# A change to a kernel

A Trainium2 kernel in raw Bass. Each change is traced through the code before it is run; then its result is given, and at the end why.

## The inputs

From the reference program:

~~~python
D_MODEL = 2048
BATCH = 1
SEQ = 256
DEPTH = 1
DEC_BATCH = 8
DEC_SEQ = 1
PAST_LEN = 2048
PAGE_SIZE = 128
CONV_W = 4
SSD_HEAD_DIM = 64
SSD_INNER = D_MODEL // 2
SSD_HEADS = SSD_INNER // SSD_HEAD_DIM
SSD_GROUPS = 2
SSD_HPG = SSD_HEADS // SSD_GROUPS
SSD_STATE = 128
SSD_CHUNK = 128
SSD_CONV_DIM = SSD_INNER + 2 * SSD_GROUPS * SSD_STATE
GDN_DK = 128
GDN_DV = 128
GDN_VDIM = D_MODEL // 2
GDN_HEADS = GDN_VDIM // GDN_DV
GDN_CHUNK = 64
GDN_CONV_DIM = GDN_HEADS * (2 * GDN_DK + GDN_DV)
D_MIX = SSD_INNER + GDN_VDIM
IN_SPLITS = (SSD_INNER, SSD_CONV_DIM, SSD_HEADS, GDN_CONV_DIM, GDN_HEADS, GDN_HEADS, GDN_VDIM)
IN_DIM = SSD_INNER + SSD_CONV_DIM + SSD_HEADS + GDN_CONV_DIM + 2 * GDN_HEADS + GDN_VDIM
PEER_HEADS = 8
PEER_NKEYS = 128
PEER_EXPERTS = PEER_NKEYS * PEER_NKEYS
PEER_DKEY = 256
PEER_TOPK = 16
PEER_BLOCK = 128
EPS = 1e-6
kernel_name = "hymba_ssd_gdn_peer_adaln_step"
~~~

The reference program's inputs, by name, type and shape:

~~~text
x_prompt: float32 [1, 256, 2048]
x_sample: float32 [8, 1, 2048]
c_prompt: float32 [1, 2048]
c_sample: float32 [8, 2048]
state_ssd: float32 [1, 8, 16, 64, 128]
state_ssd_conv: float32 [1, 8, 3, 1536]
state_gdn: float32 [1, 8, 8, 128, 128]
state_gdn_conv: float32 [1, 8, 3, 3072]
w_ada: float32 [1, 2048, 12288]
b_ada: float32 [1, 12288]
norm1_w: float32 [1, 2048]
norm2_w: float32 [1, 2048]
w_in: float32 [1, 2048, 6688]
ssd_conv_w: float32 [1, 4, 1536]
ssd_conv_b: float32 [1, 1536]
ssd_dt_bias: float32 [1, 16]
ssd_A_log: float32 [1, 16]
ssd_D: float32 [1, 16]
ssd_norm_w: float32 [1, 1024]
gdn_conv_w: float32 [1, 4, 3072]
gdn_dt_bias: float32 [1, 8]
gdn_A_log: float32 [1, 8]
gdn_norm_w: float32 [1, 128]
w_out: float32 [1, 2048, 2048]
peer_w_q: float32 [1, 2048, 2048]
peer_sub_keys: float32 [1, 8, 2, 128, 128]
peer_u: float32 [1, 16384, 2048]
peer_v: float32 [1, 16384, 2048]
final_norm_w: float32 [2048]
~~~

## The kernel

This version passes the check below. Parts that the changes do not touch are left out, as marked.

~~~python
from contextlib import ExitStack
import concourse.bass as bass
from concourse import mybir
ALU = mybir.AluOpType
ACT = mybir.ActivationFunctionType
F32 = mybir.dt.float32
F32R = mybir.dt.float32r
BF16 = mybir.dt.bfloat16
U32 = mybir.dt.uint32
SB = 56280
AX = mybir.AxisListType.X
P = 128
D = 2048
KT = D // P
TP, TS = 256, 8
T = TP + TS
NC = 9
CH = 128
HS, HG = 16, 8
CT = 36
TQ, TK, TV, TX, TB, TC = 0, 8, 16, 24, 32, 34
RAW = 3 + TP + 4 * TS
CV = RAW - 3
# ... lines 24 to 26 left out
TILES = ((TP, TS), (0, P), (P, P))
GT = 8
NG = TP // GT
TG = 32
# ... lines 31 to 38 stand in the diff
T_REST = T_ADA2 + 48
T_Q = T_OUT + N_OUT
T_U = T_Q + N_Q
L_OUT = N_CONV + N_GATE
L_Q = L_OUT + N_OUT
L_E = L_Q + N_Q
# ... lines 45 to 68 left out
class Steps:
    def __init__(self, eng, sem):
        self.eng, self.sem, self.base, self.k = eng, sem, 0, 0
    def mark(self, ins):
        ins.then_inc(self.sem, 1)
        self.k += 1
    def settle(self):
        self.eng.wait_ge(self.sem, self.base + self.k)
    def link(self, ins):
        self.mark(ins)
        self.settle()
# ... lines 80 to 82 left out
    def leave(self, count):
        assert self.k == self.per, (self.k, self.per)
        self.base, self.k = self.out + count * self.per, 0
def build(nc, a, o):
    with ExitStack() as ctx:
        sem_of = {}
        def sem(name):
            name = REUSED[name][0] if name in REUSED else name
            if name not in sem_of:
                sem_of[name] = ctx.enter_context(nc.semaphore(name))
            return sem_of[name]
        def past(name):
            return REUSED[name][1]
        ps = ctx.enter_context(nc.psum_tensor("ps", [P, 8, 512], F32))
        left = [0]
        at = (nc.sbuf_base + 31) // 32 * 32
        placed = [0]
        def view(off, *dims, parts=P, of=F32):
            n = 1
            for d in dims:
                n *= d
            assert off + (n if of is not BF16 else n // 2) <= SB, (off, n)
            placed[0] += 1
            v = nc.alloc_sbuf_tensor_at(f"sb{placed[0]}", [parts, n], of, offset=at + 4 * off, align_bytes=8)[:, :]
            if len(dims) == 2:
                v = v.rearrange("p (a b) -> p a b", b=dims[1])
            elif len(dims) == 3:
                v = v.rearrange("p (a b c) -> p a b c", b=dims[1], c=dims[2])
            elif len(dims) == 4:
                v = v.rearrange("p (a b c d) -> p a b c d", b=dims[1], c=dims[2], d=dims[3])
            return v
# ... lines 114 to 136 left out
        hT = take(KT, T)
        mod = take(96, NC)
# ... lines 139 to 154 left out
        n1w, n2w, fnw, bada = pview(16), pview(16), pview(16), pview(96)
        convw = pview(CT * 4)
        convb, dcol, ynw, onw = pview(CT), pview(8), pview(8), pview(1)
        rbias, ralog = pview(1)[0:32], pview(1)[0:32]
# ... lines 159 to 162 left out
        xT = take(KT, T)
# ... lines 164 to 171 left out
        left[0] = tmp_off
        raw, cac = take(4, RAW), take(4, CV)
        cso, csi = take(CT, 9, 3), take(CT, 8, 3)
        left[0] = zg_off
        wsm = take(KT, 32)
        cT = take(KT, NC)
        xbr, abr, polyr, z1r, z2r = (take(T, parts=32) for _ in range(5))
        rbias2 = take(2, parts=32)
        left[0] = br_off
        whi, whi_f = take_r(2, KT, P)
        wlo, _ = take_r(2, KT, P)
        left[0] = tmp_off + 6700
        sgr = take(T, parts=32)
        smp = take(24, parts=32)
# ... lines 186 to 193 left out
        spr, dAr = take(T, parts=32), take(T, parts=32)
        csr = take(TP, parts=32)
        hTl = view(hT_off, KT, T, of=F32R)
# ... lines 197 to 203 stand in the diff
        assert left[0] <= SB, left[0]
        left[0] = hT_off
        xdt, xwf = take(2, 1024), take(2, 1024)
        left[0] = tmp_off
# ... lines 208 to 213 left out
        left[0] = hT_off
        kf, vf, kb, Dm, LT, QK, Tm, Tt = (take(4, 128) for _ in range(8))
        left[0] = tmp_off
# ... lines 217 to 220 left out
        left[0] = tail_off + 1280
# ... lines 222 to 226 left out
        left[0] = hT_off
        gst1 = take(32, 128)
        assert left[0] <= hT_off + KT * T
        left[0] = tmp_off
# ... lines 231 to 237 left out
        left[0] = tmp_off
# ... lines 239 to 248 left out
        left[0] = Aoh_off
# ... lines 250 to 256 left out
        hs = view(Boh_off, D, parts=TS)
        x1t = view(hT_off, 2, D)
        stage = view(xT_off, 128, TG)
        left[0] = cv_off
# ... lines 261 to 282 left out
        left[0] = sqb_off
# ... lines 284 to 291 left out
        left[0] = cand_off
# ... lines 293 to 298 left out
        left[0] = sk_off
# ... lines 300 to 315 left out
        def _(sp):
            landed = [sem(f"w_landed{s}") for s in range(SLOTS)]
            gemm_done = sem("gemm_done")
            lo_ready = sem("lo_ready")
            sp.dma_start(cT, a["condT"]).then_inc(sem("ld_cond"), 16)
            def tiles(src, free, n0, count, t0=0, first=0):
                with sp.Fori(first, count // SLOTS) as i:
                    for s in range(SLOTS):
                        sp.wait_ge(free, i * SLOTS + (n0 + s - SLOTS + 1))
                        sp.dma_start(wring[:, s, :, :], src[i * SLOTS + (t0 + s)]).then_inc(landed[s], 16)
            def four(src, free, n0, t0=0):
                for s in range(SLOTS):
                    sp.wait_ge(free, n0 + s - SLOTS + 1)
                    sp.dma_start(wring[:, s, :, :], src[t0 + s]).then_inc(landed[s], 16)
            for s in range(SLOTS):
                sp.dma_start(wring[:, s, :, :], a["w_ada"][s]).then_inc(landed[s], 16)
                if s == 0:
                    sp.dma_start(cst, a["consts"]).then_inc(sem("ld_const"), 16)
                    sp.dma_start(par, a["params"]).then_inc(sem("ld_par"), 16)
                if s == 1:
                    sp.dma_start(xT, a["xT"]).then_inc(sem("ld_x"), 16)
# ... lines 337 to 347 stand in the diff
            v_rows = a["peer_v"].rearrange("(a b) d -> b a d", b=P)
            def expert(n, src, at):
                sp.wait_ge(lo_ready, n - SLOTS + 1)
                sp.dma_start(wring[:, at % SLOTS, :, :].rearrange("p k n -> p (k n)"), src).then_inc(landed[at % SLOTS], 16)
# ... lines 352 to 356 left out
            for u in range(NE + 3):
# ... lines 358 to 366 left out
                if u == S_ROWS + 5:
                    sp.wait_ge(sem("hs_ready"), 4)
                    sp.dma_start(a["hs_dram"], hs[0:TS]).then_inc(sem("hs_stored"), 16)
# ... lines 370 to 397 left out
            for tb in range(2):
                for half in range(2):
                    sp.wait_ge(sem("y_ready"), 2 * tb + half + 1 + past("y_ready"))
                    sp.dma_start(o["y_p"][tb * P:(tb + 1) * P, half * (D // 2):(half + 1) * (D // 2)],
                                 x2[:, tb, half * (D // 2):(half + 1) * (D // 2)]).then_inc(sem("y_stored"), 16)
# ... lines 403 to 405 left out
        def _(pe):
            landed = [sem(f"w_landed{s}") for s in range(SLOTS)]
            gemm_done = sem("gemm_done")
            sq_n = [0]
            norms = [0]
            def mm(out, l, r, start=True, stop=True):
# ... lines 412 to 420 stand in the diff
                for k in range(KT):
                    last = mm(out, wlo[:, b, k, :], high[:, k, :], False, k == KT - 1)
                last.then_inc(gemm_done, 1)
# ... lines 424 to 436 left out
            def ada_part(s):
                for j in range(4):
                    last = pe.matmul(ps[32 * j:32 * j + 32, 6, :], sT[:, 4 * s + j, :],
                                     wring[:, s, :, :].rearrange("p (k c) n -> p k (c n)", k=4)[:, j, :],
                                     start=s == 0, stop=s == SLOTS - 1, tile_position=(0, 32 * j))
                last.then_inc(gemm_done, 1)
            def ada_turn(n, col):
                pe.wait_ge(sem("ada_sb"), n)
                for j in range(4):
                    last = mm(ps[:, 7, bass.ds(col + j * NC, NC)], adasb[:, j * P:(j + 1) * P], sel)
                last.then_inc(sem("ada_ps"), 1)
            def ada_first(first, last):
                with pe.Fori(first, last) as i:
                    for s in range(SLOTS):
                        pe.wait_ge(landed[s], i * 16 + 16)
                        ada_part(s)
                    ada_turn(i + 1, i * (SLOTS * NC))
# ... lines 454 to 466 stand in the diff
            pe.wait_ge(sem("raw_ready"), 3 * (N_CONV + SLOTS))
            with pe.Fori(0, N_GATE // SLOTS) as i:
                for s in range(SLOTS):
                    pe.wait_ge(sem("zg_ready"), i * SLOTS + s + 1)
                    tile(ps[:, s, 0:T], s % 2, i * SLOTS + (N_CONV + s), h1h, hTl)
                    pe.wait_ge(sem("norm_sqrt"), i * SLOTS + (s + 1))
                    pe.wait_ge(sem("sq_ready"), i * SLOTS + (KT + s + 1))
                    mm(ps[:, 4 + (s + 1) % 2, 0:T], ones, sqb[:, s, :]).then_inc(sem("sq_used"), 1)
            norms[0] += N_GATE
            sq_n[0] += N_GATE
            pe.wait_ge(sem("small_rows"), 1)
# ... lines 478 to 486 left out
            pe.wait_ge(sem("zg_ready"), N_GATE + SLOTS)
            pe.wait_ge(sem("cv_ready"), 2 * CT + 8)
# ... lines 489 to 539 left out
            pe.wait_ge(sem("y_evac"), 24)
            for j in range(4):
                tr(ps[0:8, 0, j * 128:(j + 1) * 128], cv[:, TB + j, TP:T]).then_inc(sem("bc_ps"), 1)
            def ada(i, j):
# ... lines 544 to 550 stand in the diff
            pe.wait_ge(sem("hso_ready"), 2)
            with pe.Fori(0, 4) as i:
                pe.wait_ge(sem("kf_ready"), i * 2 + 2)
                pe.wait_ge(sem("kb_ready"), i + 1)
# ... lines 555 to 574 left out
                for l in range(1, LV):
# ... lines 576 to 588 left out
                    for p in range(4):
                        last = mm(ps[:, 1, p * 128:(p + 1) * 128], Xb[:, p, :], Tt[:, p, :])
                    last.then_inc(sem("tt_ps"), 1)
                    if l % 2:
                        ada(i, (0, 3, 0, 6, 0, 9)[l])
                pe.wait_ge(sem("t_ready"), i * (2 * LV) + 2 * LV)
                pe.wait_ge(sem("rv_ready"), i * 2 + 1)
                for h in range(2):
# ... lines 597 to 603 stand in the diff
                last.then_inc(sem("s_ps"), 1)
                for h in range(2):
                    mm(ps[:, 5, (2 * h) * 128:(2 * h + 1) * 128], VN[:, 2 * h, :], QK[:, 2 * h, :])
                pe.wait_ge(sem("s_ready"), i + 1)
                for h in range(2):
                    last = mm(ps[:, 0, 256 + h * 128:256 + (h + 1) * 128], kf[:, 2 * h + 1, :], S1[:, h, :])
# ... lines 610 to 615 left out
                for h in range(2):
                    out = ps[:, 5, (2 * h + 1) * 128:(2 * h + 2) * 128]
                    mm(out, S1[:, h, :], qg[:, h, :], True, False)
                    last = mm(out, VN[:, 2 * h + 1, :], QK[:, 2 * h + 1, :], False, True)
                last.then_inc(sem("o_ps"), 1)
                for h in range(2):
                    last = mm(ps[:, 1, h * 128:(h + 1) * 128], kd[:, 2 * h + 1, :], VN[:, 2 * h + 1, :])
                last.then_inc(sem("s_ps"), 1)
            def ada_rest(g):
# ... lines 625 to 631 stand in the diff
            norm(4)
            pe.wait_ge(sem("qkp_ready"), 1)
            mm(ps[:, 1, 0:64], ones, qkp).then_inc(sem("qk_ps"), 1)
            pe.wait_ge(sem("kq_ready"), 1)
            pe.wait_ge(sem("ld_gst"), 128)
            for j in range(64):
                if j == 32:
                    ada_rest(1)
                last = mm(ps[:, 2, 2 * j:2 * j + 2], gst[j // 32][:, j % 32, :], kq[:, j, :])
            last.then_inc(sem("skq_ps"), 1)
            pe.wait_ge(sem("vns_ready"), 1)
            tr(ps[0:64, 3, 0:128], vn).then_inc(sem("vrow_ps"), 1)
# ... lines 644 to 650 stand in the diff
                    pe.wait_ge(sem("x1_done"), i * SLOTS + s + 1)
                    tile(ps[:, s, 0:T], s % 2, i * SLOTS + (L_OUT + s), mixh, mixl)
            norm(KT)
            def scores(i, s):
                pe.wait_ge(sem("q_staged"), i * SLOTS + s + 1)
                pe.wait_ge(sem("score_used"), i * SLOTS + s + 1)
                for half in range(2):
# ... lines 658 to 661 left out
            pe.sem_inc(sem("score_ps"), SLOTS)
            pe.wait_ge(sem("ld_sk"), 16)
            pe.wait_ge(sem("norm_sqrt"), norms[0])
            pe.wait_ge(sem("hl_ready"), 8)
# ... lines 666 to 672 left out
            def u_tile(u):
                n, b = L_E + u, u % 2
                pe.wait_ge(sem("hi_ready"), n + 1)
                if u < 2:
                    pe.wait_ge(sem("q_ready"), N_Q + SLOTS)
# ... lines 678 to 682 left out
                pe.wait_ge(sem("lo_ready"), n + 1)
# ... lines 684 to 801 left out
                        pe.wait_ge(sem("lo_ready"), n + 1)
# ... lines 803 to 812 left out
                    pe.wait_ge(sem("lo_ready"), n + 1)
# ... lines 814 to 822 left out
        def _(act):
            gemm_done = sem("gemm_done")
# ... lines 825 to 833 left out
            def root(scale, bias, bank=4):
# ... lines 835 to 837 left out
                if k >= 2:
                    act.wait_ge(sem("norm_free"), k - 1)
# ... lines 840 to 846 left out
            act.sem_inc(sem("raw_ready"), 3 * SLOTS)
            act.sem_inc(sem("zg_ready"), SLOTS)
            act.sem_inc(sem("q_ready"), SLOTS)
            act.sem_inc(sem("cv_ready"), 8)
            act.sem_inc(sem("gdn_free"), 1)
            act.wait_ge(sem("ld_cond"), 16)
            act.wait_ge(sem("s_zero"), 1)
            act.activation(sT[:, :, 0:NC], cT, ACT.Silu).then_inc(sem("cond_ready"), 1)
            def ada_first(first, last):
                with act.Fori(first, last) as i:
                    act.wait_ge(gemm_done, i * SLOTS + SLOTS)
                    act.copy(adasb, ps[:, 6, :]).then_inc(sem("ada_sb"), 1)
            ada_first(0, 4)
            act.wait_ge(sem("ld_const"), 16)
            act.wait_ge(sem("ld_x"), 16)
# ... lines 862 to 876 stand in the diff
                act.wait_ge(sem(f"w_landed{slot}"), lands)
                act.copy(whi[:, slot % 2], wring[:, slot]).then_inc(sem("hi_ready"), 1)
            def high_h(k, dst):
                for j in range(0, KT, 4):
                    act.wait_ge(sem("h_ready"), 4 * k + j // 4 + 1)
                    act.copy(dst[:, j:j + 4, :], hT[:, j:j + 4, :]).then_inc(sem("hth_ready"), 1)
# ... lines 883 to 890 stand in the diff
                    act.wait_ge(gemm_done, i * SLOTS + (T_CONV + s + 1))
                    act.copy(raw[:, s, 3:3 + TP], ps[:, s, 0:TP]).then_inc(sem("raw_ready"), 1)
                    act.copy(samp[:, :, 3], ps[:, s, TP:T]).then_inc(sem("raw_ready"), 1)
                    act.copy(samp[:, :, 0:3], csi[:, i * SLOTS + s, :, :]).then_inc(sem("raw_ready"), 1)
                    act.wait_ge(sem("raw_ready"), i * (3 * SLOTS) + 3 * (SLOTS + s + 1))
                    act.copy(cso[:, i * SLOTS + s, 0, :], raw[:, s, TP:TP + 3]).then_inc(sem("cso_ready"), 1)
                    act.copy(cso[:, i * SLOTS + s, 1:9, :], samp[:, :, 1:4]).then_inc(sem("cso_ready"), 1)
                    high_after(i, s, T_CONV)
                    act.wait_ge(sem("conv_done"), i * SLOTS + s + 1)
                    act.activation(cv[:, i * SLOTS + s, 0:TP], cac[:, s, 0:TP], ACT.Silu,
                                   bias=convb[:, bass.ds(i * SLOTS + s, 1)]).then_inc(sem("cv_ready"), 1)
                    act.activation(cv[:, i * SLOTS + s, TP:T],
                                   cac[:, s, 3 + TP:3 + TP + 29:4],
                                   ACT.Silu, bias=convb[:, bass.ds(i * SLOTS + s, 1)]).then_inc(sem("cv_ready"), 1)
            def gates(i, scale, bias, more=True):
                for s in range(SLOTS):
                    act.wait_ge(sem("sq_used"), i * SLOTS + (KT + s - 3))
                    act.activation(sqb[:, s, :], cv[:, i * SLOTS + s, :], ACT.Square).then_inc(sem("sq_ready"), 1)
                    act.wait_ge(gemm_done, i * SLOTS + (T_GATE + s + 1))
# ... lines 910 to 914 left out
                    act.wait_ge(sem("norm_free"), i * SLOTS + (s + 1))
                    act.activation(nrm[:, (s + 1) % 2, :], ps[:, 4 + (s + 1) % 2, 0:T], ACT.Sqrt, scale=scale,
                                   bias=bias).then_inc(sem("norm_sqrt"), 1)
            act.wait_ge(sem("cv_ready"), 2 * CT + 8)
# ... lines 919 to 925 left out
            act.wait_ge(sem("dA_ready"), 1)
            act.activation(smp[:, 0:8], dAr[:, TP:T], ACT.Exp).then_inc(sem("smp_exp"), 1)
            act.wait_ge(sem("w_sub"), 1)
            act.wait_ge(sem("cso_stored"), 16)
            act.activation(Wt, Wt, ACT.Exp).then_inc(sem("w_exp"), 1)
            act.activation(LE1, BR[:, 0:24, TP - 1], ACT.Exp).then_inc(sem("w_exp"), 1)
            act.activation(nbe, cst2[:, 1, 16:24], ACT.Exp).then_inc(sem("w_exp"), 1)
            act.wait_ge(sem("bt_ps"), 1)
            act.copy(Bt.rearrange("p c n -> p (c n)"), ps[:, 7, :]).then_inc(sem("bt_ready"), 1)
            act.wait_ge(sem("m_sub"), 1)
            act.activation(Mb, Mb, ACT.Exp).then_inc(sem("m_exp"), 1)
            act.wait_ge(sem("h1_ps"), 1)
            act.copy(h1T.rearrange("p (g n) -> p g n", g=2), ps[:, 0:2, :]).then_inc(sem("h1_ready"), 1)
# ... lines 939 to 943 left out
            act.activation(Mb, Mb, ACT.Exp).then_inc(sem("m_exp"), 1)
            act.wait_ge(sem("m_used"), 1)
            act.activation(Mb, BR[:, 0:HS, CH:TP], ACT.Exp).then_inc(sem("m_exp"), 1)
            act.wait_ge(sem("y_ps"), 16)
            act.wait_ge(sem("hf_ps"), 1)
            act.wait_ge(sem("norm_free"), 17)
            act.wait_ge(sem("bc_ps"), 4)
            act.copy(bcs[0:8], ps[0:8, 0, :]).then_inc(sem("bcs_ready"), 1)
            with act.Fori(0, 4) as i:
                act.wait_ge(sem("gdn_free"), i + 1)
                kt = cv[:, bass.ds(i * 2 + TK, 2), 0:TP]
                vt = cv[:, bass.ds(i * 2 + TV, 2), 0:TP]
                act.copy(kf.rearrange("p (h c) t -> p h (c t)", h=2), kt).then_inc(sem("kf_ready"), 1)
                act.copy(vf.rearrange("p (h c) t -> p h (c t)", h=2), vt).then_inc(sem("kf_ready"), 1)
                act.wait_ge(sem("dm_sub"), i + 1)
                act.activation(Dm, Dm, ACT.Exp).then_inc(sem("dm_exp"), 1)
                act.activation(qg, BR[:, bass.ds(i * 2 + 16, 2), CH:TP], ACT.Exp).then_inc(sem("qg_exp"), 1)
# ... lines 961 to 967 stand in the diff
                    if l > 1:
                        act.wait_ge(sem("tt_ps"), i * (LV - 1) + (l - 1))
                    act.copy(Xb.rearrange("p a t -> p (a t)"), ps[:, 0, :]).then_inc(sem("x_ready"), 1)
# ... lines 971 to 978 left out
                act.copy(S1.rearrange("p h t -> p (h t)"), ps[:, 1, 0:256]).then_inc(sem("s_ready"), 1)
                act.wait_ge(sem("vn_ps"), i * 2 + 2)
                act.copy(vn4[:, :, 1, :], ps[:, 0, 0:256].rearrange("p (h t) -> p h t", h=2)
# ... lines 982 to 988 stand in the diff
            for g in range(2):
                squares([cv[:, TX + 4 * g + j, :] for j in range(4)])
                root(1.0 / 512, epsc[:, 0:1])
            ada_rest(1)
            act.wait_ge(sem("vrow_ps"), 1)
            act.copy(vrow, ps[0:64, 3, 0:128]).then_inc(sem("vrow_ready"), 1)
            act.wait_ge(sem("o_ready"), 1)
            for h in range(HG):
                squares([cv[:, TQ + h, :]])
                if h % 4:
# ... lines 999 to 1005 stand in the diff
            act.copy(mixh[:, 8:16], cv[:, TQ:TQ + 8, :]).then_inc(sem("mixh_ready"), 1)
            def high_next(i, s, t0):
                high((s + 1) % SLOTS, i * 16 + (t0 // SLOTS * 16 + 16 + 16 * ((s + 1) // SLOTS)),
                     i * SLOTS + (t0 + s))
            high(0, T_OUT // SLOTS * 16 + 16, None)
            with act.Fori(0, N_OUT // SLOTS) as i:
                for s in range(SLOTS):
                    high_next(i, s, T_OUT)
            act.wait_ge(sem("x1_done"), N_OUT + SLOTS)
# ... lines 1015 to 1018 left out
            with act.Fori(0, N_Q // SLOTS) as i:
                for s in range(SLOTS):
                    high_next(i, s, T_Q)
                    act.wait_ge(gemm_done, i * SLOTS + (T_Q + s + 1))
                    act.wait_ge(sem("score_ps"), i * SLOTS + s + 1)
                    act.copy(qst[:, s, :], ps[:, s, 0:TP]).then_inc(sem("q_staged"), 1)
                    act.copy(qTs[:, bass.ds(i * SLOTS + s, 1), :], ps[:, s:s + 1, TP:T]).then_inc(sem("q_ready"), 1)
            def spread(t):
                act.wait_ge(sem("cv_sub"), t + 1)
                c = cvv if t else cvv_s[0:64]
                act.activation(c, c, ACT.Exp).then_inc(sem("cv_exp"), 1)
            def finish(t):
                t0, n = TILES[t]
                act.wait_ge(sem("tk_ps"), t + 1)
                for j, v in enumerate((i1T, i2T, gT)):
                    act.copy(v[:, t0:t0 + n], ps[:, 7, j * 128:j * 128 + n]).then_inc(sem("tk_ready"), 1)
            def sample_rows(r):
                act.wait_ge(sem("hs_ps"), r + 1 + past("hs_ps"))
                act.copy(hs[:, r * 512:(r + 1) * 512], ps[0:TS, 6, :]).then_inc(sem("hs_ready"), 1)
            def x1_turn(r):
                act.wait_ge(sem("x1t_ps"), r + 1 + past("x1t_ps"))
                act.copy(x1t[:, r // 4, (r % 4) * 512:(r % 4 + 1) * 512], ps[:, 6, :]).then_inc(sem("x1t_ready"), 1)
            def gate_copy(g):
# ... lines 1042 to 1047 left out
                for h in range(2):
                    t0 = g % 4 * GT + 4 * h
                    act.copy(stage[:, :, t0:t0 + 4].rearrange("p a t -> p t a"),
                             ps[:, 2 + 2 * (g % 2) + h, :].rearrange("p (t a) -> p t a", t=4)).then_inc(sem("g_copied"), 1)
            def half(u):
# ... lines 1053 to 1116 left out
        def _(dve):
            gemm_done = sem("gemm_done")
            st = Steps(dve, sem("dve_steps"))
            norms = [0]
            link = st.link
            def tt(out, x, y, op):
                return dve.tensor_tensor(out, x, y, op)
            def ts(out, x, s1, s2, op0, op1=ALU.bypass):
                return dve.tensor_scalar(out, x, s1, s2, op0, op1)
            def stt(out, x, s, y, op0, op1):
                return dve.scalar_tensor_tensor(out=out, in0=x, scalar=s, in1=y, op0=op0, op1=op1)
            def inv_root():
                k = norms[0]
                norms[0] += 1
                dve.wait_ge(sem("norm_sqrt"), k + 1)
                link(dve.reciprocal(nrm[:, k % 2, :], nrm[:, k % 2, :]))
                return nrm[:, k % 2, :]
            def over(v, n, at=1):
                return v.unsqueeze(at).broadcast_to(list(v.shape[:at]) + [n] + list(v.shape[at:]))
            dve.memset(sT[:, :, NC:32], 0.0).then_inc(sem("s_zero"), 1)
            dve.sem_inc(sem("x1_done"), SLOTS)
            dve.memset(raw[:, :, 0:3], 0.0).then_inc(sem("raw_zero"), 1)
            dve.wait_ge(sem("ld_par"), 16)
            dve.wait_ge(sem("ld_const"), 16)
            def modulated(w, sh, sc, k, piece=None):
                link(stt(mod[:, sc:sc + KT, :], mod[:, sc:sc + KT, :], 1.0, over(w, NC, 2), ALU.add, ALU.mult))
                r = inv_root()
                for g in range(0, KT, 4):
                    link(tt(hT[:, g:g + 4], xT[:, g:g + 4], over(r, 4), ALU.mult))
                    for j in range(g, g + 4):
                        st.mark(ts(hT[:, j, 0:TP], hT[:, j, 0:TP], mod[:, sc + j, 0:1], mod[:, sh + j, 0:1],
                                   ALU.mult, ALU.add))
                    hs = hT[:, g:g + 4, TP:T]
                    link(tt(hs, hs, mod[:, sc + g:sc + g + 4, 1:NC], ALU.mult))
                    tt(hs, hs, mod[:, sh + g:sh + g + 4, 1:NC], ALU.add).then_inc(sem("h_ready"), 1)
                    if g and piece:
                        piece(g - 4)
                if piece:
# ... lines 1155 to 1207 stand in the diff
                        low(i * SLOTS + (N_CONV + s + 2), (s + 2) % SLOTS)
                    r = nrm[:, (s + 1) % 2, :]
                    dve.wait_ge(sem("norm_sqrt"), i * SLOTS + (s + 2))
                    link(dve.reciprocal(r, r))
                    v = cv[:, bass.ds(i * SLOTS + s, 1), :]
                    tt(v, v, over(r, 1), ALU.mult).then_inc(sem("norm_free"), 1)
# ... lines 1214 to 1233 left out
            dve.sem_inc(sem("xdt_ready"), 1)
# ... lines 1235 to 1287 left out
            dve.wait_ge(sem("norm_free"), 17)
            with dve.Fori(0, 4) as i:
# ... lines 1290 to 1334 left out
                for l in range(1, LV):
# ... lines 1336 to 1342 left out
                    if l == LV - 1:
                        dve.engine_nop().then_inc(sem("t_ready"), 1)
# ... lines 1345 to 1347 left out
                for h in range(2):
                    last = stt(Rv[:, 2 * h + 1, :], ps[:, 0, 256 + h * 128:256 + (h + 1) * 128],
                               nbe[:, bass.ds(i * 2 + h, 1)], Rv[:, 2 * h + 1, :], ALU.mult, ALU.add)
                    if h == 0:
                        st.mark(last)
                last.then_inc(sem("rv_ready"), 1)
                dve.wait_ge(sem("o_ps"), i + 1)
# ... lines 1355 to 1364 stand in the diff
                    last = stt(S2[:, h, :], S1[:, h, :], LE1[:, bass.ds(i * 2 + (16 + h), 1)],
                               ps[:, 1, h * 128:(h + 1) * 128], ALU.mult, ALU.add)
                    if h == 0:
                        st.mark(last)
                last.then_inc(sem("gdn_free"), 1)
            st.leave(4)
# ... lines 1371 to 1375 left out
            dve.sem_inc(sem("ygate_ready"), 1)
# ... lines 1377 to 1381 left out
            dve.sem_inc(sem("qkp_ready"), 1)
# ... lines 1383 to 1385 left out
            dve.sem_inc(sem("kq_ready"), 1)
            for g in range(2):
# ... lines 1388 to 1394 left out
                last.then_inc(sem("norm_free"), 1)
            dve.wait_ge(sem("norm_free"), norms[0])
            dve.sem_inc(sem("mix_ready"), 1)
# ... lines 1398 to 1405 left out
            dve.sem_inc(sem("vns_ready"), 1)
            link(tt(eight(ksm), skq[:, :, :, 1], eg, ALU.mult))
            link(tt(vsm, vn, ps[:, 1, 0:64], ALU.mult))
            link(tt(qs, eight(ksm), eight(vsm), ALU.add))
            dve.sem_inc(sem("o_ready"), 1)
            for h in range(HG):
                r = inv_root()
                v = cv[:, TQ + h, :]
                stt(v, v, onw[:, 0:1], r, ALU.mult, ALU.mult).then_inc(sem("norm_free"), 1)
# ... lines 1415 to 1429 stand in the diff
                    st.enter(i, 2 * SLOTS)
                    for s in range(SLOTS):
                        n = i * SLOTS + (8 * half + s)
                        low(i * SLOTS + (L_OUT + 8 * half + s + 1), (s + 1) % SLOTS)
                        dve.wait_ge(gemm_done, i * SLOTS + (T_OUT + 8 * half + s + 1))
                        st.mark(stt(xT[:, n, 0:TP], ps[:, s, 0:TP], mod[:, n + G1, 0:1], xT[:, n, 0:TP],
                                    ALU.mult, ALU.add))
                        link(tt(gtmp[:, s, :], ps[:, s, TP:T], mod[:, n + G1, 1:NC], ALU.mult))
                        tt(xT[:, n, TP:T], xT[:, n, TP:T], gtmp[:, s, :], ALU.add).then_inc(sem("x1_done"), 1)
                        if s == 0:
                            dve.wait_ge(sem("ld_gvb"), i * 16 + (32 * half + 16))
                        for p in range(4):
                            pair = gst[half][:, i * 16 + (4 * s + p), :]
                            stt(pair, gvb[:, 4 * s + p, :],
                                cv[:, i * 2 + (TK + 4 * half + s // 2), TP + (4 * s + p) % 8:TP + (4 * s + p) % 8 + 1],
                                pair, ALU.mult, ALU.add).then_inc(sem("gst_ready"), 1)
                st.leave(2)
            dve.wait_ge(sem("x1_done"), N_OUT + SLOTS)
# ... lines 1448 to 1571 left out
            def one_hots(g):
                b, t0 = g % 2, g * GT
# ... lines 1574 to 1739 left out
            def tt(out, x, y, op):
                return pool.tensor_tensor(out, x, y, op)
            def over(v, n, at=1):
                return v.unsqueeze(at).broadcast_to(list(v.shape[:at]) + [n] + list(v.shape[at:]))
# ... lines 1744 to 1753 left out
            pool.wait_ge(sem("cv_ready"), 2 * CT + 8)
# ... lines 1755 to 1932 left out
~~~

## The check

Each version is built for the chip and then run in the instruction-level simulator with its race detector on. The run must end, and the outputs must be finite and agree with the reference within bounds. A version can fail by a data race, a semaphore race, a deadlock, NaN or inf, wrong values, a read of memory that it has not written, or a refusal by the build. The simulator fills memory that was never written with NaN and refuses most reads of bytes that still belong to an earlier tile.

## Change 1, to the kernel above

~~~diff
--- before.py
+++ after.py
@@ -31,8 +31,10 @@
 NE = 128
 GDN_STEPS = 12
 SLOTS = 4
-N_ADA1, N_CONV, N_GATE, N_ADA2, N_OUT, N_Q = 32, CT, 16, 64, 16, 16
-T_CONV = N_ADA1
+N_ADA1, N_CONV, N_GATE, N_OUT, N_Q = 32, CT, 16, 16, 16
+N_FIRST = N_ADA1 + SLOTS
+N_ADA2 = 96 - N_FIRST
+T_CONV = N_FIRST
 T_GATE = T_CONV + N_CONV
 T_ADA2 = T_GATE + N_GATE
 T_OUT = T_ADA2 + N_ADA2
@@ -197,7 +199,7 @@
         mixl = view(left[0], KT, T, of=F32R)
         tail_off = left[0]
         SR = view(left[0], 32, 3, TS)
-        adasb = view(left[0] + 768, 512)
+        adasb = view(SB - 560, 512)
         h1h, h1h_f = take_r(KT, T)
         mixh = view(zg_off, KT, T, of=F32R)
         mixh_f = mixh.bitcast(F32)
@@ -337,11 +339,11 @@
                 if s == 2:
                     sp.dma_start(wsm, a["w_small"]).then_inc(sem("ld_wsm"), 16)
                     sp.dma_start(csi, a["conv_state"]).then_inc(sem("ld_csi"), 16)
-            tiles(a["w_ada"], gemm_done, 0, N_ADA1, first=1)
+            tiles(a["w_ada"], gemm_done, 0, N_FIRST, first=1)
             four(a["w_in"], gemm_done, T_CONV)
             tiles(a["w_in"], lo_ready, 0, N_CONV + N_GATE, first=1)
-            four(a["w_ada"], lo_ready, L_OUT, t0=N_ADA1)
-            tiles(a["w_ada"], gemm_done, T_ADA2, N_ADA2, t0=N_ADA1, first=1)
+            four(a["w_ada"], lo_ready, L_OUT, t0=N_FIRST)
+            tiles(a["w_ada"], gemm_done, T_ADA2, N_ADA2, t0=N_FIRST, first=1)
             four(a["w_out"], gemm_done, T_OUT)
             tiles(a["w_out"], lo_ready, L_OUT, N_OUT, first=1)
             tiles(a["w_q"], lo_ready, L_Q, N_Q)
@@ -412,9 +414,11 @@
                 return pe.matmul(out, l, r, start=start, stop=stop)
             def tr(out, in_):
                 return pe.transpose(out, in_, ident[0:in_.shape[0], 0:in_.shape[0]])
-            def tile(out, b, n, high, low):
+            def tile(out, b, n, high, low, groups=None):
                 pe.wait_ge(sem("hi_ready"), n + 1)
                 for k in range(KT):
+                    if groups is not None and k % 4 == 0:
+                        pe.wait_ge(sem("hl_ready"), groups + k // 4 + 1)
                     mm(out, whi[:, b, k, :], high[:, k, :], k == 0, False)
                     mm(out, whi[:, b, k, :], low[:, k, :], False, False)
                 pe.wait_ge(sem("lo_ready"), n + 1)
@@ -454,13 +458,19 @@
             ada_first(0, 4)
             norm(KT)
             ada_first(4, N_ADA1 // SLOTS)
-            pe.wait_ge(sem("h_ready"), 4)
             pe.wait_ge(sem("ld_wsm"), 16)
-            for k in range(KT):
-                last = mm(ps[0:32, 6, 0:T], wsm[:, k, :], hT[:, k, :], k == 0, k == KT - 1)
+            for g in range(SLOTS):
+                pe.wait_ge(landed[g], N_ADA1 // SLOTS * 16 + 16)
+                ada_part(g)
+                pe.wait_ge(sem("h_ready"), g + 1)
+                for k in range(4 * g, 4 * g + 4):
+                    last = mm(ps[0:32, 5, 0:T], wsm[:, k, :], hT[:, k, :], k == 0, k == KT - 1)
             last.then_inc(sem("small_done"), 1)
-            pe.wait_ge(sem("hl_ready"), 4)
-            with pe.Fori(0, N_CONV // SLOTS) as i:
+            ada_turn(N_FIRST // SLOTS, N_ADA1 * NC)
+            for s in range(SLOTS):
+                pe.wait_ge(sem("raw_ready"), 3 * (s + 1))
+                tile(ps[:, s, 0:T], s % 2, s, h1h, hTl, groups=None if s else 0)
+            with pe.Fori(1, N_CONV // SLOTS) as i:
                 for s in range(SLOTS):
                     pe.wait_ge(sem("raw_ready"), i * (3 * SLOTS) + 3 * (s + 1))
                     tile(ps[:, s, 0:T], s % 2, i * SLOTS + s, h1h, hTl)
@@ -544,7 +554,7 @@
                 s, n = j % SLOTS, j // SLOTS
                 pe.wait_ge(landed[s], i * 48 + (T_ADA2 // SLOTS * 16 + 16 * n + 16))
                 if s == 0 and n:
-                    ada_turn(i * 3 + (N_ADA1 // SLOTS + n), (n - 1) * (SLOTS * NC))
+                    ada_turn(i * 3 + (N_FIRST // SLOTS + n), (n - 1) * (SLOTS * NC))
                 ada_part(s)
             pe.wait_ge(sem("bcs_ready"), 1)
             pe.wait_ge(sem("y_evac"), 24)
@@ -597,7 +607,7 @@
                     last = mm(ps[:, 0, h * 128:(h + 1) * 128], Tt[:, 2 * h, :], Rv[:, 2 * h, :])
                 last.then_inc(sem("vn_ps"), 1)
                 ada(i, 11)
-                ada_turn(i * 3 + (N_ADA1 // SLOTS + 3), 2 * SLOTS * NC)
+                ada_turn(i * 3 + (N_FIRST // SLOTS + 3), 2 * SLOTS * NC)
                 pe.wait_ge(sem("vn_ready"), i * 2 + 1)
                 for h in range(2):
                     last = mm(ps[:, 1, h * 128:(h + 1) * 128], kd[:, 2 * h, :], VN[:, 2 * h, :])
@@ -625,7 +635,7 @@
                 for s in range(SLOTS):
                     pe.wait_ge(landed[s], 16 * (T_REST // SLOTS + g + 1))
                     ada_part(s)
-                ada_turn((T_REST - T_ADA2 + N_ADA1) // SLOTS + g + 1, g * SLOTS * NC)
+                ada_turn((T_REST - T_ADA2 + N_FIRST) // SLOTS + g + 1, g * SLOTS * NC)
             pe.wait_ge(sem("gdn_free"), 5)
             ada_rest(0)
             norm(4)
@@ -644,7 +654,8 @@
             for half in range(2):
                 for h in range(4):
                     norm(1)
-                ada_rest(2 + half)
+                if half:
+                    ada_rest(2)
             pe.wait_ge(sem("mixl_ready"), 2)
             with pe.Fori(0, N_OUT // SLOTS) as i:
                 for s in range(SLOTS):
@@ -862,15 +873,6 @@
             squares([xT[:, k, :] for k in range(KT)])
             root(1.0 / D, epsc[:, 0:1])
             ada_first(4, N_ADA1 // SLOTS)
-            act.wait_ge(sem("small_done"), 1)
-            act.wait_ge(sem("abs_ready"), 1)
-            act.activation(sgr, ps[0:32, 6, 0:T], ACT.Sigmoid).then_inc(sem("sg_ready"), 1)
-            act.wait_ge(sem("ld_par"), 16)
-            act.activation(rbias2[:, 0:1], ralog, ACT.Exp).then_inc(sem("sg_ready"), 1)
-            act.wait_ge(sem("abs_ready"), 1)
-            act.activation(abr, abr, ACT.Exp, scale=-1.0).then_inc(sem("exp_ready"), 1)
-            act.wait_ge(sem("ld_csi"), 16)
-            act.wait_ge(sem("raw_zero"), 1)
             def high(slot, lands, done):
                 if done is not None:
                     act.wait_ge(gemm_done, done)
@@ -883,8 +885,20 @@
             def high_after(i, s, t0):
                 high((s + 2) % SLOTS, i * 16 + (t0 // SLOTS * 16 + 16 + 16 * ((s + 2) // SLOTS)), None)
             high_h(0, h1h)
+            act.wait_ge(gemm_done, N_FIRST)
+            act.wait_ge(sem("ada_ps"), N_ADA1 // SLOTS)
+            act.copy(adasb, ps[:, 6, :]).then_inc(sem("ada_sb"), 1)
             for s in range(2):
                 high(s, T_CONV // SLOTS * 16 + 16, None)
+            act.wait_ge(sem("small_done"), 1)
+            act.wait_ge(sem("abs_ready"), 1)
+            act.activation(sgr, ps[0:32, 5, 0:T], ACT.Sigmoid).then_inc(sem("sg_ready"), 1)
+            act.wait_ge(sem("ld_par"), 16)
+            act.activation(rbias2[:, 0:1], ralog, ACT.Exp).then_inc(sem("sg_ready"), 1)
+            act.wait_ge(sem("abs_ready"), 1)
+            act.activation(abr, abr, ACT.Exp, scale=-1.0).then_inc(sem("exp_ready"), 1)
+            act.wait_ge(sem("ld_csi"), 16)
+            act.wait_ge(sem("raw_zero"), 1)
             with act.Fori(0, N_CONV // SLOTS) as i:
                 for s in range(SLOTS):
                     samp = raw[:, s, 3 + TP:RAW].rearrange("p (b w) -> p b w", w=4)
@@ -961,7 +975,7 @@
                 def ada_copy(n):
                     act.wait_ge(gemm_done, i * 12 + (T_ADA2 + 4 * n))
                     if n > 1:
-                        act.wait_ge(sem("ada_ps"), i * 3 + (N_ADA1 // SLOTS + n - 1))
+                        act.wait_ge(sem("ada_ps"), i * 3 + (N_FIRST // SLOTS + n - 1))
                     act.copy(adasb, ps[:, 6, :]).then_inc(sem("ada_sb"), 1)
                 for l in range(1, LV):
                     act.wait_ge(sem("x_ps"), i * LV + (l + 1))
@@ -982,7 +996,7 @@
                          ).then_inc(sem("vn_ready"), 1)
             def ada_rest(g):
                 act.wait_ge(gemm_done, T_REST + SLOTS * (g + 1))
-                act.wait_ge(sem("ada_ps"), (T_REST - T_ADA2 + N_ADA1) // SLOTS + g)
+                act.wait_ge(sem("ada_ps"), (T_REST - T_ADA2 + N_FIRST) // SLOTS + g)
                 act.copy(adasb, ps[:, 6, :]).then_inc(sem("ada_sb"), 1)
             ada_rest(0)
             act.wait_ge(sem("ygate_ready"), 1)
@@ -999,7 +1013,8 @@
                     root(1.0 / P, epsc[:, 0:1])
                 if h % 4 == 3:
                     root(1.0 / P, epsc[:, 0:1])
-                    ada_rest(2 + h // 4)
+                if h == 7:
+                    ada_rest(2)
             act.wait_ge(sem("mix_ready"), 1)
             act.copy(mixh[:, 0:8], cv[:, TX:TX + 8, :]).then_inc(sem("mixh_ready"), 1)
             act.wait_ge(sem("mix_ready"), 2)
@@ -1155,53 +1170,82 @@
                     piece(KT - 4)
                 dve.wait_ge(sem("h_ready"), 4 * k + 4)
                 dve.engine_nop().then_inc(sem("norm_free"), 1)
+            r = inv_root()
+            for g in range(0, KT, 4):
+                st.mark(tt(hT[:, g:g + 4], xT[:, g:g + 4], over(r, 4), ALU.mult))
+            st.settle()
+            dve.engine_nop().then_inc(sem("norm_free"), 1)
             dve.wait_ge(sem("ada_ps"), N_ADA1 // SLOTS)
             link(tt(mod[:, 0:32, :], ps[:, 7, 0:32 * NC].rearrange("p (n c) -> p n c", c=NC),
                     over(bada[:, 0:32], NC, 2), ALU.add))
-            modulated(n1w, 0, 16, 0)
-            dve.wait_ge(sem("small_done"), 1)
-            link(ts(xbr, ps[0:32, 6, 0:T], rbias, None, ALU.add))
-            stt(abr, xbr, -1.0, xbr, ALU.mult, ALU.max).then_inc(sem("abs_ready"), 1)
-            dve.wait_ge(sem("exp_ready"), 1)
-            link(ts(z1r, abr, 2.0, None, ALU.add))
-            link(dve.reciprocal(z1r, z1r))
-            link(tt(z1r, z1r, abr, ALU.mult))
-            link(tt(z2r, z1r, z1r, ALU.mult))
-            link(ts(polyr, z2r, 1.0 / 17, None, ALU.mult))
-            for c in (15, 13, 11, 9, 7, 5, 3):
-                link(stt(polyr, polyr, 1.0 / c, z2r, ALU.add, ALU.mult))
-            link(stt(polyr, polyr, 1.0, z1r, ALU.add, ALU.mult))
-            link(ts(polyr, polyr, 2.0, None, ALU.mult))
-            link(stt(spr, xbr, 0.0, polyr, ALU.max, ALU.add))
-            dve.wait_ge(sem("sg_ready"), 2)
-            link(ts(dAr, spr, rbias2[:, 0:1], -1.0, ALU.mult, ALU.mult))
-            link(dve.tensor_copy(smp[:, 8:16], spr[:, TP:T]))
-            dve.tensor_copy(smp[:, 16:24], sgr[:, TP:T]).then_inc(sem("small_rows"), 1)
-            dve.wait_ge(sem("small_rows"), 1)
-            dve.sem_inc(sem("dA_ready"), 1)
+            link(stt(mod[:, 16:32, :], mod[:, 16:32, :], 1.0, over(n1w, NC, 2), ALU.add, ALU.mult))
+            st.mark(tt(hT[:, :, TP:T], hT[:, :, TP:T], mod[:, 16:32, 1:NC], ALU.mult))
+            for g in range(0, KT, 4):
+                for j in range(g, g + 4):
+                    st.mark(ts(hT[:, j, 0:TP], hT[:, j, 0:TP], mod[:, 16 + j, 0:1], mod[:, j, 0:1], ALU.mult, ALU.add))
+                st.settle()
+                hs = hT[:, g:g + 4, TP:T]
+                tt(hs, hs, mod[:, g:g + 4, 1:NC], ALU.add).then_inc(sem("h_ready"), 1)
             def low(n, slot):
                 dve.wait_ge(sem("hi_ready"), n + 1)
                 tt(wlo[:, slot % 2], wring[:, slot], whi_f[:, slot % 2], ALU.subtract).then_inc(sem("lo_ready"), 1)
             def low_h(k, high, to, j):
                 dve.wait_ge(sem("hth_ready"), 4 * k + j // 4 + 1)
                 tt(to[:, j:j + 4, :], hT[:, j:j + 4, :], high[:, j:j + 4, :], ALU.subtract).then_inc(sem("hl_ready"), 1)
+            dve.wait_ge(sem("small_done"), 1)
+            link(ts(xbr, ps[0:32, 5, 0:T], rbias, None, ALU.add))
+            stt(abr, xbr, -1.0, xbr, ALU.mult, ALU.max).then_inc(sem("abs_ready"), 1)
             for j in range(0, KT, 4):
                 low_h(0, h1h_f, hTl, j)
             low(0, 0)
             low(1, 1)
-            with dve.Fori(0, N_CONV // SLOTS) as i:
+            def softplus(part):
+                if part == 0:
+                    dve.wait_ge(sem("exp_ready"), 1)
+                    link(ts(z1r, abr, 2.0, None, ALU.add))
+                    link(dve.reciprocal(z1r, z1r))
+                elif part == 1:
+                    link(tt(z1r, z1r, abr, ALU.mult))
+                    link(tt(z2r, z1r, z1r, ALU.mult))
+                    link(ts(polyr, z2r, 1.0 / 17, None, ALU.mult))
+                    for c in (15, 13):
+                        link(stt(polyr, polyr, 1.0 / c, z2r, ALU.add, ALU.mult))
+                elif part == 2:
+                    for c in (11, 9, 7, 5, 3):
+                        link(stt(polyr, polyr, 1.0 / c, z2r, ALU.add, ALU.mult))
+                else:
+                    link(stt(polyr, polyr, 1.0, z1r, ALU.add, ALU.mult))
+                    link(ts(polyr, polyr, 2.0, None, ALU.mult))
+                    link(stt(spr, xbr, 0.0, polyr, ALU.max, ALU.add))
+                    dve.wait_ge(sem("sg_ready"), 2)
+                    link(ts(dAr, spr, rbias2[:, 0:1], -1.0, ALU.mult, ALU.mult))
+                    link(dve.tensor_copy(smp[:, 8:16], spr[:, TP:T]))
+                    dve.tensor_copy(smp[:, 16:24], sgr[:, TP:T]).then_inc(sem("small_rows"), 1)
+                    dve.wait_ge(sem("small_rows"), 1)
+                    dve.sem_inc(sem("dA_ready"), 1)
+            def convolve(i, s):
+                w = lambda j: convw[:, bass.ds(i * (4 * SLOTS) + (4 * s + j), 1)]
+                dve.wait_ge(sem("raw_ready"), i * (3 * SLOTS) + 3 * (SLOTS + s + 1))
+                dve.wait_ge(sem("cv_ready"), i * (2 * SLOTS) + 2 * (s + 1))
+                link(ts(cac[:, s, :], raw[:, s, 0:CV], w(0), None, ALU.mult))
+                for j in (1, 2):
+                    link(stt(cac[:, s, :], raw[:, s, j:j + CV], w(j), cac[:, s, :], ALU.mult, ALU.add))
+                stt(cac[:, s, :], raw[:, s, 3:3 + CV], w(3), cac[:, s, :], ALU.mult, ALU.add
+                    ).then_inc(sem("conv_done"), 1)
+                low(i * SLOTS + (s + 2), (s + 2) % SLOTS)
+            softplus(0)
+            for s in range(SLOTS):
+                convolve(0, s)
+                if s < 3:
+                    softplus(s + 1)
+            dve.wait_ge(sem("ada_ps"), N_FIRST // SLOTS)
+            link(tt(mod[:, N_ADA1:N_FIRST, :], ps[:, 7, N_ADA1 * NC:N_FIRST * NC].rearrange("p (n c) -> p n c", c=NC),
+                    over(bada[:, N_ADA1:N_FIRST], NC, 2), ALU.add))
+            with dve.Fori(0, N_CONV // SLOTS - 1) as i:
                 st.enter(i, 3 * SLOTS)
                 for s in range(SLOTS):
-                    w = lambda j: convw[:, bass.ds(i * (4 * SLOTS) + (4 * s + j), 1)]
-                    dve.wait_ge(sem("raw_ready"), i * (3 * SLOTS) + 3 * (SLOTS + s + 1))
-                    dve.wait_ge(sem("cv_ready"), i * (2 * SLOTS) + 2 * (s + 1))
-                    link(ts(cac[:, s, :], raw[:, s, 0:CV], w(0), None, ALU.mult))
-                    for j in (1, 2):
-                        link(stt(cac[:, s, :], raw[:, s, j:j + CV], w(j), cac[:, s, :], ALU.mult, ALU.add))
-                    stt(cac[:, s, :], raw[:, s, 3:3 + CV], w(3), cac[:, s, :], ALU.mult, ALU.add
-                        ).then_inc(sem("conv_done"), 1)
-                    low(i * SLOTS + (s + 2), (s + 2) % SLOTS)
-            st.leave(N_CONV // SLOTS)
+                    convolve(i + 1, s)
+            st.leave(N_CONV // SLOTS - 1)
             def gates(i, more=True):
                 for s in range(SLOTS):
                     if s < 2 or more:
@@ -1355,10 +1399,10 @@
                 link(dve.tensor_copy(cv[:, bass.ds(i * 2 + TQ, 2), 0:TP],
                                      ps[:, 5, :].rearrange("p (h t) -> p h t", h=2)))
                 sample_sum(1)
-                dve.wait_ge(sem("ada_ps"), i * 3 + (N_ADA1 // SLOTS + 3))
-                st.mark(tt(mod[:, bass.ds(i * 12 + 32, 12), :],
+                dve.wait_ge(sem("ada_ps"), i * 3 + (N_FIRST // SLOTS + 3))
+                st.mark(tt(mod[:, bass.ds(i * 12 + N_FIRST, 12), :],
                            ps[:, 7, 0:12 * NC].rearrange("p (n c) -> p n c", c=NC),
-                           over(bada[:, bass.ds(i * 12 + 32, 12)], NC, 2), ALU.add))
+                           over(bada[:, bass.ds(i * 12 + N_FIRST, 12)], NC, 2), ALU.add))
                 dve.wait_ge(sem("s_ps"), i * 2 + 2)
                 dve.wait_ge(sem("s2_free"), i + 1)
                 for h in range(2):
@@ -1415,15 +1459,15 @@
             dve.wait_ge(sem("norm_free"), norms[0])
             tt(cv[:, TQ:TQ + 8, :], cv[:, TQ:TQ + 8, :], zg[:, 8:16, :], ALU.mult).then_inc(sem("mix_ready"), 1)
             dve.wait_ge(sem("gst_scaled"), 2)
-            dve.wait_ge(sem("ada_ps"), (N_ADA1 + N_ADA2) // SLOTS)
+            dve.wait_ge(sem("ada_ps"), (N_FIRST + N_ADA2) // SLOTS)
             for j, t in enumerate((TX, TQ)):
                 dve.wait_ge(sem("mixh_ready"), j + 1)
                 tt(mixl[:, 8 * j:8 * j + 8], cv[:, t:t + 8, :], mixh_f[:, 8 * j:8 * j + 8], ALU.subtract
                    ).then_inc(sem("mixl_ready"), 1)
             low(L_OUT, 0)
-            dve.wait_ge(sem("ada_ps"), (N_ADA1 + N_ADA2) // SLOTS)
-            link(tt(mod[:, 80:96, :], ps[:, 7, 0:16 * NC].rearrange("p (n c) -> p n c", c=NC),
-                    over(bada[:, 80:96], NC, 2), ALU.add))
+            dve.wait_ge(sem("ada_ps"), (N_FIRST + N_ADA2) // SLOTS)
+            link(tt(mod[:, 84:96, :], ps[:, 7, 0:12 * NC].rearrange("p (n c) -> p n c", c=NC),
+                    over(bada[:, 84:96], NC, 2), ALU.add))
             G1 = 32
             for half in range(2):
                 with dve.Fori(0, 2) as i:
~~~

### Trace

1. Hunks in order.
 - Constants: N_FIRST=36, N_ADA2=60, T_CONV=36, T_GATE=72, T_ADA2=88, T_REST=136, T_OUT=148 (still 148).
 - `adasb` moves to SB-560.
 - SP: w_ada and w_in tile counts on `gemm_done`, `lo_ready`.
 - PE: `tile` gains `groups`; the small projection moves to bank 5 and interleaves with four ada tiles in bank 6; one more turn goes to bank 7; the first conv trip is peeled.
 - PE and ACT: GDN and `ada_rest` indices; one rest group fewer.
 - ACT: sigmoid and exp go after `high_h`; one extra `adasb` copy.
 - DVE: norm split, softplus cut into parts, conv trip 0 peeled, `mod` slices at 36 and 84.

2. SP counts. `tiles(a["w_ada"], gemm_done, 0, N_FIRST, first=1)` runs i=1..8. At i=8, slot s waits for gemm_done 29+s and loads tile 32+s, taking landed[s] to 144. `four(a["w_in"], gemm_done, T_CONV)` waits for 33+s, which is the completion of `ada_part(s)` on tile 32+s, and takes landed to 160. PE waits for `N_ADA1 // SLOTS * 16 + 16` = 144; ACT's `high(s, T_CONV // SLOTS * 16 + 16, None)` waits for 160. Later, `four(... t0=36)` and i=1..14 load tiles 36 to 95. The last is 14*4+36+3=95, so all 96 are used once.

3. Is the new turn safe on banks 6 and 7? PE's turn 8 waited for ada_sb 8, so ACT has read bank 6 before `ada_part(0)` restarts it. ACT's new copy waits for gemm_done 36 and ada_ps 8, so bank 6 is complete and the old `adasb` has been consumed. PE then runs `ada_turn(9, 288)`, writing bank 7 columns 288 to 323. DVE reads bank 7 columns 0 to 287 for `mod[:, 0:32]`; that is a bank collision if unordered. PE passed `h_ready` 4 first, and DVE raises `h_ready` only after that read was linked. DVE's later read waits for ada_ps 9. Both accesses are ordered.

4. Bank 5. The small product accumulates there while `ada_part` accumulates in bank 6. The Trainium skill's PSUM page gives the zero region as the bank times the quadrants written, so the two open groups do not clear each other. Norm 0 uses the default bank 4. Readers: DVE's `xbr` is linked before `abs_ready`, and ACT's sigmoid waits for `abs_ready`, so these two do not read bank 5 together. The next bank-5 writer is the gate loop, behind raw_ready counts that ACT reaches after the sigmoid and behind conv work that DVE does after `xbr`. No overlap remains.

5. Can the start deadlock? PE waits for h_ready g+1 between ada parts; DVE needs only norm_sqrt 1 and ada_ps 8, both already produced. ACT's `high_h` waits for h_ready 1..4, then gemm_done 36, which PE reaches after h_ready 3. ACT copies `adasb`, fills whi 0 and 1, then waits for small_done, which PE raises before turn 9. DVE waits for small_done, raises abs_ready, then takes hth_ready 1..4 and hi_ready 1, 2. ACT waits for abs_ready only after giving those. PE's tile 0 needs hi_ready 1, hl_ready 1..4, lo_ready 1, all supplied. DVE's `softplus(0)` needs exp_ready, which ACT gives before the conv loop. No cycle.

6. Conv trip 0. raw_ready starts at 12. PE waits for 3, 6, 9, 12. ACT waits for gemm_done 37 and brings raw_ready to 15; `convolve(0,0)` waits for 15 and cv_ready 2 (preset 8). It raises conv_done 1, then `low(2, 2)` waits for hi_ready 3, given by `high_after` before ACT waits for conv_done. Trip 1: PE starts at i=1 with raw_ready 15; DVE's i=0 calls `convolve(1, s)`. Last: i=7 calls trip 8, tiles 32 to 35. Each call links three times, so 12 steps match `st.enter(i, 3 * SLOTS)`, and `st.leave` gets 8 trips. `enter` is left out.

7. Does `hTl`, which aliases hT, destroy the small product's input? `low_h` writes hTl in place, but DVE has waited for small_done, and hth_ready shows ACT's copy has read the group. In `tile`, hl_ready g+1 covers both h1h and hTl of k=4g..4g+3, and tile 0 passes all four before tile 1 runs without group waits.

8. Split norm. hT is written once by `xT * r`, then `st.settle()`. The sample product is marked, the `ts` marks follow, and a settle precedes each sample add. Token and sample columns are disjoint. Shapes are [P,16,8] on both sides of the sample product. The `r` buffer is released by norm_free after the settle: one increment, as before. xT is loaded, since norm_sqrt follows ACT's ld_x wait. The result is still (x·r)·(1+sc)·w + sh.

9. Longer lives. xbr, abr, z1r, z2r, polyr now live through trip 0. From zg_off they take 512+144+1320+2=1978 words, inside zg's 16*264. Previously ACT went on to h1h and whi while DVE still ran softplus with no wait between, so an alias there would already have been an unordered access. raw and cac are at tmp_off, separate views; the offsets are left out. `rbias2` and `sgr` are covered by sg_ready 2 before dAr and the smp copy.

10. Is `hs = hT[...]` a scope hazard? It now makes `hs` local to the whole DVE function, hiding the outer `hs` view. The printed users of the outer one are ACT's `sample_rows` and SP's store; modulated has its own. DVE lines 1448 to 1571 are left out, so a DVE use cannot be excluded, but none is printed.

11. GDN and rest. Turns are i*3+9+n: i=0 gives 10, 11, 12; i=3 ends at 21. ACT's gemm_done is i*12+88+4n, and PE's landed first target is 22*16+16=368, tile 88. `mod` slices 36+12i cover 36 to 83. Rest: turns 22, 23, 24 with `ada_rest(0..2)`; the third waits for landed 37*16 and gemm_done 148. Its columns 0 to 107 feed `mod[:, 84:96]`. ACT calls rest 2 at h==7 and PE when half is 1, after the same eight norms. The final wait is (36+60)/4=24.

12. `adasb` placement. Words SB-560 to SB-49 are inside `view`'s assertion. The old place overlapped h1h from tail_off, which would now be fatal, since turn 9 runs while h1h is live. Whether h1h, or the views from `tail_off + 1280`, reach past SB-560 depends on offsets left out; nothing printed shows an overlap.

13. Weighing. Every printed count, bank order and wait agrees. The riskiest new access is PE's turn 9 into bank 7 beside DVE's read, closed by `pe.wait_ge(sem("h_ready"), g + 1)`. Residual doubt lies in the hidden tail layout and the shadowed `hs`. The forecast is a pass.

Verdict before the run: it passes the check (chance of passing: 79 in 100).

### Result

The version passed the check. It also gave the right result on a Trainium2 chip.

## Why change 1 passed

A near version failed with a data race:

~~~text
PsumBankConflict: PSUM bank conflict (core 0): Activation READ(ps) and the earlier DVE READ(ps) both use PSUM bank 5, partitions 0-31, and nothing orders them: the earlier instruction is DVE instruction #32 and engine Activation is only synchronized with DVE instructions through #31.
[cut]
~~~

From that version to this one:

~~~diff
--- before.py
+++ after.py
@@ -892,4 +892,5 @@
                 high(s, T_CONV // SLOTS * 16 + 16, None)
             act.wait_ge(sem("small_done"), 1)
+            act.wait_ge(sem("abs_ready"), 1)
             act.activation(sgr, ps[0:32, 5, 0:T], ACT.Sigmoid).then_inc(sem("sg_ready"), 1)
             act.wait_ge(sem("ld_par"), 16)
~~~

The place most likely to break is bank 5, where the small product now lands. Both `link(ts(xbr, ps[0:32, 5, 0:T], rbias, None, ALU.add))` on DVE and `act.activation(sgr, ps[0:32, 5, 0:T], ACT.Sigmoid)` on ACT read it, and `small_done` releases both engines at once. The rule comes from the Trainium skill's PSUM page: two engines may not use one bank and quadrant together, and it counts reads against reads. The message agrees.

What keeps them apart is `act.wait_ge(sem("abs_ready"), 1)` before the sigmoid. DVE raises `abs_ready` on the `stt` issued after `link` has waited for the `xbr` read, so ACT starts after that read has completed.

The near version lacks only this line. Its message names an Activation read and DVE instruction #32, both on bank 5, partitions 0-31; #32 is likely the `xbr` read. The later `abs_ready` wait still stood there, before the exp of `abr`, but it comes after the sigmoid on ACT and cannot protect it. ACT's "through #31" likely comes from its `h_ready` waits in `high_h`.

The kernel before the change held the same pair on bank 6 behind the same wait. The near version's behaviour on a chip: not run.

The trace in hindsight. The forecast was right, and step 4 decided it: it ordered the two bank-5 readers by `abs_ready`, the line the near version lacks. Step 5 correctly placed that wait after the `high` calls, so it makes no cycle.

Step 11 has a slip: for the third rest turn it says "Its columns 0 to 107". With g=2 that turn writes columns 72 to 107; the three turns together fill 0 to 107. The conclusion about `mod[:, 84:96]` stands.

Steps 9, 10 and 12 rested partly on left-out lines: the size of zg and the offsets, later DVE uses of `hs`, and the tail layout. The pass settles those doubts for this check, and the correct chip result agrees.

To carry over. When a change moves a matmul result to another PSUM bank or moves the code that reads it, list every engine that reads that bank and find the wait ordering each pair, two reads included. A shared producer semaphore releases both readers and orders neither against the other.
